# A change to a kernel

A Trainium2 kernel in raw Bass. Each change is traced through the code before it is run; then its result is given, and at the end why.

## The inputs

From the reference program:

~~~python
D_MODEL = 1024
BATCH = 1
SEQ = 128
DEPTH = 2
DEC_BATCH = 1
DEC_SEQ = 2048
PAST_LEN = 128
GRID_W = 64
D_MIX = D_MODEL
BRANCH_W = D_MIX // 4
Q_BLOCK = 128
ROPE_THETA = 10000.0
EPS = 1e-6
MLA_V = 64
MLA_HEADS = BRANCH_W // MLA_V
MLA_NOPE = 64
MLA_ROPE = 32
MLA_QK = MLA_NOPE + MLA_ROPE
MLA_Q_RANK = 192
MLA_KV_RANK = 128
MLA_W = MLA_HEADS * MLA_V
SSD_P = 64
SSD_HEADS = BRANCH_W // SSD_P
SSD_W = SSD_HEADS * SSD_P
SSD_GROUPS = 2
SSD_N = 64
SSD_CONV = 3
SSD_CHUNK = 128
SSD_CONV_CH = SSD_W + 2 * SSD_GROUPS * SSD_N
CF_W = BRANCH_W
CF_K = 31
GQA_HD = 64
GQA_HEADS = BRANCH_W // GQA_HD
GQA_KV_HEADS = 2
GQA_W = GQA_HEADS * GQA_HD
SPLITS = (MLA_Q_RANK, MLA_KV_RANK, MLA_ROPE, MLA_W,
          SSD_CONV_CH, 2 * SSD_HEADS, SSD_W,
          CF_W, CF_W, CF_W,
          GQA_W, GQA_KV_HEADS * GQA_HD, GQA_KV_HEADS * GQA_HD, GQA_W)
IN_W = sum(SPLITS)
kernel_name = 'hybrid_diffusion_mla_ssd_conformer_gqa'
~~~

The reference program's inputs, by name, type and shape:

~~~text
x_prompt: float32 [1, 128, 1024]
x_sample: float32 [1, 2048, 1024]
cache_mla_ckv: float32 [1, 2, 128, 128]
cache_mla_krope: float32 [1, 2, 128, 32]
cache_gqa_k: float32 [1, 2, 128, 2, 64]
cache_gqa_v: float32 [1, 2, 128, 2, 64]
state_ssd: float32 [1, 2, 2, 4, 64, 64]
c: float32 [1, 1024]
c_ctx: float32 [1024]
w_mod: float32 [2, 1024, 3072]
b_mod: float32 [2, 3072]
norm_g: float32 [2, 1024]
w_in: float32 [2, 1024, 2920]
w_out: float32 [2, 1024, 1024]
mla_q_norm_g: float32 [2, 192]
mla_w_uq: float32 [2, 192, 384]
mla_kv_norm_g: float32 [2, 128]
mla_w_ukv: float32 [2, 128, 512]
mla_q_head_g: float32 [2, 96]
mla_k_head_g: float32 [2, 96]
ssd_conv_w: float32 [2, 3, 512]
ssd_conv_b: float32 [2, 512]
ssd_dt_bias: float32 [2, 2, 4]
ssd_a_log: float32 [2, 2, 4]
ssd_d: float32 [2, 4]
ssd_norm_g: float32 [2, 256]
cf_conv_w: float32 [2, 31, 256]
cf_conv_b: float32 [2, 256]
cf_ln_g: float32 [2, 256]
cf_ln_b: float32 [2, 256]
gqa_q_g: float32 [2, 64]
gqa_k_g: float32 [2, 64]
~~~

## The kernel

This version passes the check below. Parts that the changes do not touch are left out, as marked.

~~~python
from contextlib import ExitStack
import numpy as np
import concourse.bass as bass
from concourse import mybir
F32 = mybir.dt.float32
F32R = mybir.dt.float32r
I32 = mybir.dt.int32
ALU = mybir.AluOpType
ACT = mybir.ActivationFunctionType
AX = mybir.AxisListType
P = 128
D = 1024
DC = D // P
DEPTH = 2
LAT = 2048
NLAT = LAT // P
NT = NLAT + 1
CTX = NT - 1
# ... lines 19 to 26 left out
IN_W = 2920
QR, KVR, ROPE, NOPE, QK, HD = 192, 128, 32, 64, 96, 64
# ... lines 29 to 34 left out
        row = np.repeat(np.arange(LAT // GRID_W), GRID_W).astype(np.float32)
# ... lines 36 to 46 left out
START = 1
class Chain:
    def __init__(self, eng, sem, per=0, n=0):
        self.eng, self.sem, self.base, self.per, self.k = eng, sem, n * per if per else 0, per, 0
# ... lines 51 to 54 left out
    def go(self, ins):
        self.k += 1
        ins.then_inc(self.sem, 1)
    def tile(self, n):
        assert self.k in (0, self.per), (self.sem, self.k)
        self.base, self.k = n * self.per, 0
    def end(self):
        assert self.k in (0, self.per), (self.sem, self.k)
class Lagged(Chain):
    def __call__(self, ins):
        self.k += 1
        ins.then_inc(self.sem, 1)
        if self.k > 1:
            self.eng.wait_ge(self.sem, self.base + self.k - 1 + START)
    def settle(self):
        self.eng.wait_ge(self.sem, self.base + self.k + START)
def emit(ins, sem, eng, value):
    ins.then_inc(sem, 1)
    eng.wait_ge(sem, value + START)
def rsqrt_steps(dve, step, y, v, t):
    step(dve.tensor_scalar(y.bitcast(I32), v.bitcast(I32), -0.5, 1597463007.0, ALU.mult, ALU.add))
    for _ in range(3):
        step(dve.scalar_tensor_tensor(t, y, -0.5, y, ALU.mult, ALU.mult))
# ... lines 78 to 83 stand in the diff
    def sb(self, name, shape, dt=F32):
        return self.x.enter_context(self.nc.sbuf_tensor(f"{self.tag}_{name}", shape, dt))
    def ps(self, name, shape):
        return self.x.enter_context(self.nc.psum_tensor(f"{self.tag}_{name}", shape, F32))
# ... lines 88 to 98 stand in the diff
        s = Scope(nc, x, "const")
        made, stored = s.sem("made"), s.sem("stored")
        zeros = s.sb("zeros", [32, 2304])
        block = s.block()
# ... lines 103 to 118 left out
        def _(sp):
            sp.wait_ge(made, 11 + START)
            for h in range(4, NH):
# ... lines 122 to 198 stand in the diff
def rope_steps(pool, step, t1, t2, src, cos, sin):
    h = src.shape[1]
    def over_heads(tab):
        return tab.unsqueeze(1).broadcast_to([P, h, tab.shape[-1]])
    step(pool.tensor_tensor(t1, src, over_heads(cos), ALU.mult))
    q = src.shape[-1] // 4
    for b in range(2):
# ... lines 206 to 216 stand in the diff
        gkv = s.sb("gkv", [P, KVR])
# ... lines 218 to 224 stand in the diff
        junk = s.sb("junk", [P, D])
        pss, pv, pr, ptmp = (s.sb(n, [P, 1]) for n in ("pss", "pv", "pr", "ptmp"))
# ... lines 227 to 253 left out
        XY = s.sb("XY", [P, 4, P + 2 * hx])
# ... lines 255 to 260 left out
        fb = s.sb("fb", [P, 2])
        QST = s.sb("QST", [QK, 4, P])
# ... lines 263 to 269 stand in the diff
                 "st_dt st_v3 st_v st_q st_k st_g st_gd st_xc st_yc st_out act_steps act_pre dve_steps dve_pre "
                 "taps padded hist_ready xy_ready xh_ready xc_ready conv_ready conv_steps act_hist "
                 "pool_steps").split()
        q = {n: s.sem(n) for n in names}
        block = s.block()
        @block.sync
        def _(sp):
# ... lines 277 to 283 left out
            with nc.allow_non_contiguous_dma(reason="broadcast gains"):
                sp.dma_start(wuq[:, :, :], A["mla_w_uq"][l].rearrange("(a p) n -> p a n", a=2)).then_inc(q["small"], 16)
                sp.dma_start(wukv[:, :], A["mla_w_ukv"][l]).then_inc(q["small"], 16)
                sp.dma_start(gq[:, :], A["mla_q_norm_g"][l].partition_broadcast(P)).then_inc(q["small"], 16)
                sp.dma_start(gkv[:, :], A["mla_kv_norm_g"][l].partition_broadcast(P)).then_inc(q["small"], 16)
                for h in range(8):
                    g = A["mla_q_head_g" if h < 4 else "mla_k_head_g"]
                    sp.dma_start(qkg[:, h, :], g[l].partition_broadcast(P)).then_inc(q["small"], 16)
                for h in range(6):
                    g = A["gqa_q_g" if h < 4 else "gqa_k_g"]
                    sp.dma_start(gg[:, h, :], g[l].partition_broadcast(P)).then_inc(q["small"], 16)
            def load_x(m, par):
                if not (isinstance(m, int) and m == 0):
                    sp.wait_ge(q["xn_ready"], m + START)
# ... lines 298 to 308 stand in the diff
                sp.dma_start(cb[:, :], A["ssd_conv_b"][l].rearrange("(f p) -> p f", p=P)).then_inc(q["taps"], 16)
                for f in range(2):
                    sp.dma_start(fw[:, f, :], A["cf_conv_w"][l][:, f * P:(f + 1) * P].rearrange("k p -> p k")).then_inc(q["taps"], 16)
                sp.dma_start(fb[:, :], A["cf_conv_b"][l].rearrange("(f p) -> p f", p=P)).then_inc(q["taps"], 16)
            def store_conv(m, at, width, par):
                sp.wait_ge(q["xc_ready"], m + 1 + START)
                sp.dma_start(S.XC[:, :, bass.ds(at, P + 2 * hx * width)].rearrange("f p t -> p f t"),
# ... lines 316 to 319 left out
            def tile(n, par, last, conv=True):
# ... lines 321 to 323 left out
                sp.dma_start(S.DT[bass.ds(n * P, P), :], E0[:, 352:360]).then_inc(q["st_dt"], 16)
# ... lines 325 to 337 left out
                sp.dma_start(S.G[bass.ds(n * P, P), :], GT[:, :]).then_inc(q["st_gd"], 16)
                if not last:
                    sp.wait_ge(q["qkr_ready"], n + 1 + START)
                    sp.dma_start(rp[:, :], A["rope"][bass.ds((n + 1) * P, P), :]).then_inc(q["rp_loaded"], 16)
# ... lines 342 to 345 left out
            for n, per in (("st_dt", 16), ("st_v3", 32), ("st_v", 16), ("st_q", 16), ("st_k", 16), ("st_g", 96),
                           ("st_gd", 16), ("st_xc", 16), ("st_yc", 16)):
                sp.wait_ge(q[n], per * NT + START)
            sp.wait_ge(q["st_out"], 64 + START)
        @block.scalar
        def _(act):
            step = Chain(act, q["act_steps"], 7)
            def pre(m, par):
                act.wait_ge(q["x_loaded"], (m + 1) * 16 + START)
                emit(act.activation(junk[:, :], xt[par][:, :], ACT.Square, accum_out=pss[:, :]), q["ss_ready"], act, m + 1)
                act.wait_ge(q["r_ready"], m + 1 + START)
# ... lines 357 to 368 stand in the diff
                        emit(ins, q["ht_act"], act, m + 1)
            def tile(n, par, last, conv=True):
# ... lines 371 to 373 left out
                step(act.activation(E0[:, :], b[2][:, 0:360], ACT.Copy))
# ... lines 375 to 425 left out
                for o in range(2):
                    rows = slice(o * HD, (o + 1) * HD)
# ... lines 428 to 450 left out
        def _(dve):
# ... lines 452 to 462 left out
            def conv_x(m, par, width=0):
# ... lines 464 to 469 left out
                for k in (0, 2):
                    for f in range(4):
# ... lines 472 to 474 left out
                        ins = dve.scalar_tensor_tensor(XY[:, f, 0:w_], X[:, f, k:k + w_], cw[:, f, k:k + 1], XY[:, f, 0:w_],
# ... lines 476 to 486 left out
            def conv_g(m, par, taps, width=0):
                X, w_ = TW if width else GW[par], P + 2 * hg * width
                for k in taps:
                    for f in range(2):
# ... lines 491 to 497 left out
                        ins = dve.scalar_tensor_tensor(y, X[:, f, k:k + w_], fw[:, f, k:k + 1], y, ALU.mult, ALU.add)
                        if final:
                            emit(ins, q["conv_ready"], dve, m + 1)
                        else:
                            conv(ins)
            def pre(m, par):
                pst = Chain(dve, q["dve_pre"], RSQRT + 3, m)
                dve.wait_ge(q["ss_ready"], m + 1 + START)
                pst(dve.tensor_scalar(pv[:, :], pss[:, :], 1.0 / D, EPS, ALU.mult, ALU.add))
                rsqrt_steps(dve, lambda i: pst(i) if pst.k < RSQRT else emit(i, q["r_ready"], dve, m + 1),
# ... lines 508 to 520 stand in the diff
                        emit(ins, q["ht_dve"], dve, m + 1)
                pst.end()
            def tile(n, par, last, with_conv=True):
# ... lines 524 to 560 left out
                def rows(a, b_, w_):
# ... lines 562 to 614 left out
        def _(pe):
# ... lines 616 to 622 left out
            def tokens(par, bank, parts):
                at = 0
# ... lines 625 to 636 left out
            def tile(n, par, last):
# ... lines 638 to 649 left out
                pe.transpose(b[7][:, 2 * P:3 * P], ck[:, :], K.ident[:, :]).then_inc(q["s1_done"], 1)
                pe.wait_ge(q["gates_ready"], n + START)
                tokens(par, 4, [(C_G, D_Q), (D_G, IN_W)]).then_inc(q["t2_done"], 1)
# ... lines 653 to 667 left out
                for pair in range(3):
                    mm = pe.transpose(b[5][:, pair * P:(pair + 1) * P],
                                      GR[:, 2 * pair:2 * pair + 2, :].rearrange("p h d -> p (h d)"), K.ident[:, :])
                mm.then_inc(q["s5_done"], 1)
# ... lines 672 to 678 stand in the diff
            tile(CTX, 0, True)
def cache_phase(nc, A, K, S, l):
    with ExitStack() as x:
        s = Scope(nc, x, f"cache{l}")
# ... lines 683 to 697 left out
        pt, pkv, pk, pgk = (s.ps(n, [P, 512]) for n in ("pt", "pkv", "pk", "pgk"))
        loaded, turned, copied, kv_done, sq_ready, kn_ready, kt_done, st_ready, stored, ach, dch = (
            s.sem(n) for n in ("loaded", "turned", "copied", "kv_done", "sq_ready", "kn_ready", "kt_done",
                               "st_ready", "stored", "act_steps", "dve_steps"))
        block = s.block()
# ... lines 703 to 722 left out
        def _(pe):
            pe.wait_ge(loaded, 96 + START)
            pe.transpose(pt[:, 0:P], ck[:, :], K.ident[:, :]).then_inc(turned, 1)
            pe.wait_ge(copied, 1 + START)
            pe.matmul(pkv[:, :], ckT[:, :], wukv[:, :], start=True, stop=True).then_inc(kv_done, 1)
            for h in range(2):
                pe.transpose(pgk[0:HD, h * P:(h + 1) * P], gk[:, h, :], K.ident[:, :])
            pe.wait_ge(kn_ready, 1 + START)
            for h in range(4):
                mm = pe.transpose(pk[0:QK, h * P:(h + 1) * P], KN[:, h, :], K.ident[:, :])
            mm.then_inc(kt_done, 1)
# ... lines 734 to 773 left out
def _scan_prepare(nc, A, K, S, l, dt, dA, Sb, Sp, init):
    with ExitStack() as x:
        s = Scope(nc, x, f"prep{l}")
        n8 = [P, NT, 8]
        bias = s.sb("bias", [P, 8])
# ... lines 779 to 781 left out
        pt = s.ps("pt", [P, 512])
        loaded, zeroed, s_loaded, t_ready, u_ready, ln_ready, turned, dch = (
            s.sem(n) for n in ("loaded", "zeroed", "s_loaded", "t_ready", "u_ready", "ln_ready", "turned", "dve_steps"))
        block = s.block()
        @block.sync
        def _(sp):
            with nc.allow_non_contiguous_dma(reason="narrow rows"):
                sp.dma_start(dt[:, :, :], S.DT.rearrange("(n p) c -> p n c", p=P)).then_inc(loaded, 16)
                sp.dma_start(bias[:, :], A["ssd_dt_bias"][l].rearrange("d h -> (d h)").partition_broadcast(P)).then_inc(loaded, 16)
                sp.dma_start(al[:, :], A["ssd_a_log"][l].rearrange("d h -> (d h)").partition_broadcast(P)).then_inc(loaded, 16)
                sp.wait_ge(zeroed, 1 + START)
                for dr in range(2):
                    for grp in range(2):
                        sp.dma_start(si[:, dr, grp, grp * HD:(grp + 1) * HD],
                                     A["state_ssd"][0, l, dr, 2 * grp:2 * grp + 2].rearrange("h p n -> (h p) n")).then_inc(s_loaded, 16)
        @block.gpsimd
        def _(pool):
            for i in range(2):
                pool.memset(Sb[i][:, :], 0.0)
                pool.memset(Sp[i][:, :], 0.0)
            pool.memset(si[:, :, :, :], 0.0).then_inc(zeroed, 1)
        @block.tensor
        def _(pe):
            pe.wait_ge(s_loaded, 64 + START)
            for i in range(4):
                mm = pe.transpose(pt[:, i * P:(i + 1) * P], si[:, i // 2, i % 2, :], K.ident[:, :])
            mm.then_inc(turned, 1)
        @block.scalar
        def _(act):
            act.wait_ge(t_ready, 1 + START)
            act.activation(t[:, :, :], t[:, :, :], ACT.Exp)
            act.activation(al[:, :], al[:, :], ACT.Exp).then_inc(u_ready, 1)
            act.wait_ge(t_ready, 2 + START)
            act.activation(g[:, :, :], u[:, :, :], ACT.Ln).then_inc(ln_ready, 1)
        @block.vector
        def _(dve):
            step = Chain(dve, dch)
            dve.wait_ge(loaded, 48 + START)
# ... lines 820 to 832 left out
            step(dve.scalar_tensor_tensor(dA[:, :, :], dt[:, :, :], -1.0, al[:, :].unsqueeze(1).broadcast_to(n8),
# ... lines 834 to 841 stand in the diff
    def v(ap, g):
        return ap[g * HD:(g + 1) * HD, 2 * g * HD:(2 * g + 2) * HD].rearrange("p (h d) -> p h d", h=2)
    for g, order in ((0, step.go), (1, step)):
        dec = decay[g * HD:(g + 1) * HD, 2 * g:2 * g + 2].unsqueeze(2).broadcast_to([HD, 2, HD])
# ... lines 846 to 848 left out
def _scan_backward(nc, A, K, S, l, dt, dA, Sb, Sc, init):
    W4 = 4 * HD
    AFTER, BEFORE, UPTO, FROM = range(4)
    with ExitStack() as x:
        s = Scope(nc, x, f"back{l}")
        X = [s.sb(f"X{i}", [P, 3, P]) for i in range(2)]
# ... lines 855 to 858 left out
        pt = [s.ps(f"pt{i}", [P, 512]) for i in range(2)]
        ps = [s.ps(f"ps{i}", [P, 512]) for i in range(2)]
        x_loaded = [s.sem(f"x_loaded{i}") for i in range(2)]
        stored = [s.sem(f"stored{i}") for i in range(2)]
        turned, xt_ready, xw_ready, st_done, s_ready, dch, uch, ach, first = (
            s.sem(n) for n in ("turned", "xt_ready", "xw_ready", "st_done", "s_ready", "dve_steps", "update_steps",
                               "act_steps", "first"))
        block = s.block()
# ... lines 867 to 875 left out
        def _(sp):
            def load(n, par):
                sp.dma_start(X[par][:, :, :], S.XC[0:3, :, bass.ds(conv_at(n, 1), P)].rearrange("f p t -> p f t")).then_inc(x_loaded[par], 16)
            load(CTX, 0)
            def body(k, par, cnt, n, kind):
                if kind == 0:
                    load(NLAT - 1, 1)
                else:
                    sp.wait_ge(s_ready, k + START)
                    sp.dma_start(S.SB[bass.ds(n, 1), :, :].rearrange("n p c -> p (n c)"), Sb[par][:, :]).then_inc(stored[par], 16)
# ... lines 886 to 911 left out
            def body(k, par, cnt, n, n_next, cnt_next):
                if n_next is not None:
                    turn(k + 1, 1 - par, n_next, cnt_next, not is_ctx(n))
                pe.wait_ge(xw_ready, k + 1 + START)
                pe.matmul(ps[par][:, 0:W4], XT[par][:, 2 * P:3 * P], xw[par][:, :, :].rearrange("p h d -> p (h d)"),
                          start=True, stop=True).then_inc(st_done, 1)
# ... lines 918 to 920 left out
        def _(act):
            step = Chain(act, ach, 1)
            def body(k, par, cnt, n, n_next, cnt_next):
                step.tile(k)
                act.wait_ge(turned, k + 1 + START)
                if not is_ctx(n):
                    act.wait_ge(s_ready, k - 1 + START)
                step(act.activation(ex[par][:, :], pt[par][:, 384:392], ACT.Exp))
                emit(act.activation(XT[par][:, :], pt[par][:, 0:384], ACT.Copy), xt_ready, act, k + 1)
            walk(act, body)
# ... lines 931 to 954 left out
def _scan_forward(nc, A, K, S, l, dt, dA, Sp, Sc, init):
    W4 = 4 * HD
    AFTER, BEFORE, UPTO, FROM = range(4)
    with ExitStack() as x:
        s = Scope(nc, x, f"fwd{l}")
        X = [s.sb(f"X{i}", [P, 4, P]) for i in range(2)]
# ... lines 961 to 967 left out
        G = s.sb("G", [P, 2, 2, P])
# ... lines 969 to 977 left out
        pA, pG0, pG1, pF, pR, pY, pO, pT = (s.ps(n, [P, 512]) for n in ("pA", "pG0", "pG1", "pF", "pR", "pY", "pO", "pT"))
        small = s.sem("small")
        loaded = [s.sem(f"loaded{i}") for i in range(2)]
        stored = [s.sem(f"stored{i}") for i in range(2)]
# ... lines 982 to 984 left out
        block = s.block()
# ... lines 986 to 1004 left out
            def load(n, par, ctx=False):
                sp.dma_start(X[par][:, :, :], S.XC[:, :, bass.ds(conv_at(n, 1), P)].rearrange("f p t -> p f t")).then_inc(loaded[par], 16)
                sp.dma_start(Z[par][:, :], S.G[bass.ds(n * P, P), 256:512]).then_inc(loaded[par], 16)
                if not ctx:
                    sp.dma_start(Sp[par][:, W4:2 * W4], S.SB[bass.ds(n, 1), :, :].rearrange("n p c -> p (n c)")).then_inc(loaded[par], 16)
# ... lines 1010 to 1109 left out
        def _(pool):
            def body(k, par, n, cnt_next, cnt):
                pool.wait_ge(q["dts_ready"], k + 1 + START)
                pool.wait_ge(q["seg_done"], k + START)
                for dr, tri in ((0, UPTO), (1, FROM)):
                    emit(pool.tensor_tensor(R[:, dr, :, :], K.tri[:, tri, :].unsqueeze(1).broadcast_to([P, 4, P]),
                                            per_head(dAs[par][:, 4 * dr:4 * dr + 4], P), ALU.mult),
                         q["R_ready"], pool, 2 * k + 1 + dr)
                pool.wait_ge(q["xt_ready"], k + 1 + START)
                pool.wait_ge(q["y_ready"], k + START)
                emit(pool.tensor_tensor(xd[:, :, :], h4(XT[par][:, 0:W4]), per_head(dsk[:, :]), ALU.mult),
                     q["xd_ready"], pool, k + 1)
            pool.wait_ge(small, 16 + START)
            walk(pool, body)
# ... lines 1124 to 1175 left out
def attention_phase(nc, A, K, S, l):
# ... lines 1177 to 1179 left out
    NB = 4
    BODY = 2 * NB
# ... lines 1182 to 1189 left out
    with ExitStack() as x:
# ... lines 1191 to 1206 left out
        p1 = [s.ps(f"p1{i}", [P, 512]) for i in range(2)]
# ... lines 1208 to 1214 left out
        block = s.block()
# ... lines 1216 to 1220 left out
        def _(sp):
            def body(j, final):
                for hb in range(2):
                    for b in range(NB):
                        i = NB * hb + b
                        sp.wait_ge(q["o_ready"], j * BODY + i + 1 + START)
                        sp.dma_start(S.O[b * 512:(b + 1) * 512, bass.ds((j * 2 + hb) * HD, HD)].rearrange("(t p) d -> p t d", p=P),
                                     Ost[b % 2][:, :, :]).then_inc(q[f"stored{b % 2}"], 16)
            walk(sp, body)
            for i in range(2):
                sp.wait_ge(q[f"stored{i}"], 16 * NH * NB // 2 + START)
# ... lines 1232 to 1369 left out
            def load(h, par):
                act.dma_start(kraw[:, :], S.KT[bass.ds(h, 1), :, 0:KEYS].rearrange("h r t -> r (h t)")).then_inc(q["k_loaded"], 16)
                act.dma_start(qraw[:, :], S.QT[bass.ds(h, 1), :, 0:LAT].rearrange("h r t -> r (h t)")).then_inc(q["q_loaded"], 16)
                act.dma_start(V[par][:, :, :], S.V[bass.ds(h, 1), :, 0:NKT, :].rearrange("h p s d -> p (h s d)")).then_inc(q[f"v_loaded{par}"], 16)
# ... lines 1374 to 1411 left out
        def _(dve):
# ... lines 1413 to 1441 left out
            def add(B, i, p):
                sums, pair = acc[i % 2], Pb[p % 3]
                dve.wait_ge(q["exp_done"], B * NPAIR + p + 1 + START)
                if p == 0:
# ... lines 1446 to 1448 left out
                    ins = dve.tensor_tensor(sums[:, :], pair[:, 0:512], pair[:, 512:1024], ALU.add)
                else:
# ... lines 1451 to 1455 left out
                    ins = dve.tensor_tensor(sums[:, :], sums[:, :], pair[:, 0:512], ALU.add)
                emit(ins, q["acc_done"], dve, B * ND + DP.index(p) + 1)
            def body(j, final):
                for i in range(BODY):
                    B = j * BODY + i
                    last = final and i == BODY - 1
# ... lines 1462 to 1483 left out
def context_attention_phase(nc, A, K, S, l):
    with ExitStack() as x:
# ... lines 1486 to 1490 left out
        sums = s.sb("sums", [P, NH])
# ... lines 1492 to 1496 left out
        loaded, s_done, mx_ready, e_ready, t_done, t_ready, pv_done, r_ready, o_ready, stored = (
            s.sem(n) for n in ("loaded", "s_done", "mx_ready", "e_ready", "t_done", "t_ready", "pv_done", "r_ready",
                               "o_ready", "stored"))
        block = s.block()
        @block.sync
        def _(sp):
            sp.dma_start(Q[:, :, :], S.QT[:, :, CTX * P:].rearrange("h r t -> r h t")).then_inc(loaded, 16)
            sp.dma_start(Kt[:, :, :], S.KT[:, :, (CTX + 1) * P:].rearrange("h r t -> r h t")).then_inc(loaded, 16)
            sp.dma_start(V[:, :, :], S.V[:, :, CTX + 1, :].rearrange("h p d -> p h d")).then_inc(loaded, 16)
            sp.wait_ge(o_ready, 1 + START)
            sp.dma_start(S.O[CTX * P:, 0:NH * HD], O[:, :, :].rearrange("p h d -> p (h d)")).then_inc(stored, 16)
            sp.wait_ge(stored, 16 + START)
# ... lines 1509 to 1523 left out
        def _(act):
            act.wait_ge(mx_ready, 1 + START)
            for h in range(NH):
                act.activation(Pr[:, h, :], pS[:, h * P:(h + 1) * P], ACT.Exp, bias=mx[:, h:h + 1],
                               accum_out=sums[:, h:h + 1]).then_inc(e_ready, 1)
            act.wait_ge(t_done, 1 + START)
            act.activation(PT[:, :, :], pT[:, :], ACT.Copy).then_inc(t_ready, 1)
        @block.vector
        def _(dve):
            dve.wait_ge(s_done, 1 + START)
            dve.tensor_reduce(mx[:, :], pS[:, :].rearrange("p (h k) -> p h k", k=P), AX.X, ALU.max, negate=True).then_inc(mx_ready, 1)
            dve.wait_ge(e_ready, NH + START)
            dve.reciprocal(sums[:, :], sums[:, :]).then_inc(r_ready, 1)
            dve.wait_ge(r_ready, 1 + START)
# ... lines 1538 to 1544 stand in the diff
        O = [s.sb(f"O{i}", [P, 768]) for i in range(2)]
        C = [s.sb(f"C{i}", [P, 2, P]) for i in range(2)]
        cst = s.sb("cst", [P, 6])
        mv = s.sb("mv", [P, 2])
        md = s.sb("md", [P, 1])
        vv, rr, tt = (s.sb(n, [P, 2]) for n in ("vv", "rr", "tt"))
        ct, cth, c1, sq = (s.sb(n, [P, 256]) for n in ("ct", "cth", "c1", "sq"))
        ng, lg, lb = (s.sb(n, [P, 256]) for n in ("ng", "lg", "lb"))
        G = [s.sb(f"G{i}", [P, D]) for i in range(2)]
        X = [s.sb(f"X{i}", [P, D]) for i in range(2)]
# ... lines 1555 to 1559 left out
        pY = [s.ps(f"pY{i}", [P, D]) for i in range(2)]
        w_loaded = s.sem("w_loaded")
        loaded = [s.sem(f"loaded{i}") for i in range(2)]
        x_loaded = [s.sem(f"x_loaded{i}") for i in range(2)]
        stored = [s.sem(f"stored{i}") for i in range(2)]
        og_ready, t_done, ot_ready, y_done, y_ready, dch, tch, gains, halved, ct_done, sq_ready, c_ready, cth_ready = (
            s.sem(n) for n in ("og_ready", "t_done", "ot_ready", "y_done", "y_ready", "dve_steps", "scaled", "gains",
                               "halved", "ct_done", "sq_ready", "c_ready", "cth_ready"))
        block = s.block()
# ... lines 1569 to 1574 left out
        def _(sp):
            def load(n, par):
                rows = bass.ds(n * P, P)
                sp.dma_start(C[par][:, :, :], S.YC[:, :, bass.ds(conv_at(n, KW // 2), P)].rearrange("f p t -> p f t")).then_inc(loaded[par], 16)
                sp.dma_start(O[par][:, :], S.O[rows, :]).then_inc(loaded[par], 16)
                sp.dma_start(G[par][:, :], S.G[rows, :]).then_inc(loaded[par], 16)
            def load_x(n, par):
                sp.dma_start(X[par][:, :], xin[bass.ds(n * P, P), :]).then_inc(x_loaded[par], 16)
# ... lines 1583 to 1585 left out
            with nc.allow_non_contiguous_dma(reason="broadcast gains"):
                for t_, src in ((ng, "ssd_norm_g"), (lg, "cf_ln_g"), (lb, "cf_ln_b")):
                    sp.dma_start(t_[:, :], A[src][l].partition_broadcast(P)).then_inc(gains, 16)
            for c in range(DC):
                sp.dma_start(w[:, c, :], A["w_out"][l, c * P:(c + 1) * P, :]).then_inc(w_loaded, 16)
            def body(n, par, load_b, load_xt):
                if load_b:
                    sp.wait_ge(og_ready, n + 1 + START)
                    load(n + 2, par)
                if load_xt:
                    sp.wait_ge(y_ready, n + START)
# ... lines 1597 to 1605 stand in the diff
            sp.wait_ge(stored[0], 16 * (NT + 1) // 2 + START)
            sp.wait_ge(stored[1], 16 * NLAT // 2 + START)
        @block.tensor
        def _(pe):
            def turn_conv(n, par, cnt):
                pe.wait_ge(loaded[par], cnt * 48 + 48 + START)
                pe.wait_ge(ot_ready, (0 if isinstance(n, int) and n < 2 else n - 1) + START)
# ... lines 1613 to 1620 left out
            def body(n, par, cnt, turn_next=True, conv_next=True):
                pe.wait_ge(ot_ready, n + 1 + START)
                pe.wait_ge(tch, (0 if isinstance(n, int) and n < 2 else n - 1) + START)
                for half in range(2):
                    cols = slice(half * 512, (half + 1) * 512)
# ... lines 1626 to 1645 left out
        def _(act):
            def square(n, par, cnt):
                act.wait_ge(loaded[par], cnt * 48 + 48 + START)
                emit(act.activation(sq[:, :], O[par][:, 512:768], ACT.Square, accum_out=vv[:, 0:1]), sq_ready, act, n + 1)
                act.wait_ge(c_ready, n + 1 + START)
                emit(act.activation(cth[:, :], ct[:, :], ACT.Tanh), cth_ready, act, n + 1)
            square(0, 0, 0)
            def body(n, par, j, last):
                act.wait_ge(t_done, n + 1 + START)
                act.wait_ge(y_done, n + START)
                act.activation(oT[par][:, :, :], pT[par][:, :], ACT.Copy).then_inc(ot_ready, 1)
                if not last:
                    square(n + 1, 1 - par, j + par)
            walk(act, body)
        @block.vector
        def _(dve):
# ... lines 1662 to 1666 left out
            def gates(n, par, cnt):
# ... lines 1668 to 1671 left out
                halves_ = cst[:, :].rearrange("p (o c) -> p o c", o=2)
# ... lines 1673 to 1684 left out
                dve.wait_ge(loaded[par], cnt * 48 + 48 + START)
# ... lines 1686 to 1693 left out
            gates(0, 0, 0)
            def body(n, par, j, last):
# ... lines 1696 to 1702 stand in the diff
            walk(dve, body)
INPUTS = {
    "x": (NT * P, D), "cache_mla_ckv": (1, DEPTH, P, KVR), "cache_mla_krope": (1, DEPTH, P, ROPE),
    "cache_gqa_k": (1, DEPTH, P, 2, HD), "cache_gqa_v": (1, DEPTH, P, 2, HD),
    "state_ssd": (1, DEPTH, 2, 4, HD, HD), "c": (1, D), "c_ctx": (D,), "w_mod": (DEPTH, D, 3 * D),
    "b_mod": (DEPTH, 3 * D), "norm_g": (DEPTH, D), "w_in": (DEPTH, D, IN_W), "w_out": (DEPTH, D, D),
# ... lines 1709 to 1715 left out
OUTPUTS = {
    "y": (NT * P, D), "new_mla_ckv": (1, DEPTH, P, KVR), "new_mla_krope": (1, DEPTH, P, ROPE),
    "new_gqa_k": (1, DEPTH, P, 2, HD), "new_gqa_v": (1, DEPTH, P, 2, HD),
    "new_state_ssd": (1, DEPTH, 2, 4, HD, HD),
}
class Scratch:
# ... lines 1722 to 1729 stand in the diff
        self.G = dram("G", NT * P, D)
        self.DT = dram("DT", NT * P, 8)
        self.XC = dram("XC", 4, P, NT * P + 2)
        self.YC = dram("YC", 2, P, NT * P + 2 * (KW // 2))
        self.SB = dram("SB", NT, P, 256)
        self.O = dram("O", NT * P, 768)
        self.X1 = dram("X1", NT * P, D)
class Persistent:
    def __init__(self, nc, x):
        def sb(name, shape):
            return x.enter_context(nc.sbuf_tensor(name, shape, F32))
        self.ident = sb("ident", [P, P])
# ... lines 1742 to 1759 stand in the diff
                scan_phase(nc, A, K, S, l)
# ... lines 1761 to 1768 stand in the diff
    arrays = {n: np.asarray(inputs[n]) for n in INPUTS if n not in ("x", "rope")}
    arrays["x"] = np.concatenate([np.asarray(inputs["x_sample"])[0], np.asarray(inputs["x_prompt"])[0]], 0)
    arrays["rope"] = rope_table()
    nc = bacc.Bacc("TRN2", target_bir_lowering=False, num_devices=1)
    A, feeds = {}, {}
    for n, shape in INPUTS.items():
        A[n] = nc.dram_tensor(f"in_{n}", shape, F32, kind="ExternalInput").ap()
        feeds[f"in_{n}"] = np.ascontiguousarray(arrays[n])
    for n, shape in OUTPUTS.items():
        A[n] = nc.dram_tensor(f"out_{n}", shape, F32, kind="ExternalOutput").ap()
# ... lines 1779 to 1782 left out
~~~

## The check

Each version is built for the chip and then run in the instruction-level simulator with its race detector on. The run must end, and the outputs must be finite and agree with the reference within bounds. A version can fail by a data race, a semaphore race, a deadlock, NaN or inf, wrong values, a read of memory that it has not written, or a refusal by the build. The simulator fills memory that was never written with NaN and refuses most reads of bytes that still belong to an earlier tile.

## Change 1, to the kernel above

~~~diff
--- before.py
+++ after.py
@@ -78,6 +78,8 @@
         step(dve.tensor_tensor(t, t, v, ALU.mult))
         step(dve.scalar_tensor_tensor(y, t, 1.5, y, ALU.add, ALU.mult))
 RSQRT = 10
+def is_ctx(n):
+    return isinstance(n, int) and n == CTX
 class Scope:
     def __init__(self, nc, x, tag):
         self.nc, self.x, self.tag, self.sems = nc, x, tag, []
@@ -88,11 +90,13 @@
     def sem(self, name):
         self.sems.append(self.x.enter_context(self.nc.semaphore(f"{self.tag}_{name}")))
         return self.sems[-1]
-    def block(self):
+    def start(self):
         for sem in self.sems:
             self.nc.gpsimd.sem_clear(sem)
             self.nc.gpsimd.sem_inc(sem, START)
         self.nc.all_engine_barrier()
+    def block(self):
+        self.start()
         return self.x.enter_context(self.nc.Block())
 def constants_phase(nc, K, S):
     with ExitStack() as x:
@@ -122,77 +126,103 @@
                 sp.dma_start(S.QT[h, HD:QK, :], zeros[:, 0:NT * P]).then_inc(stored, 16)
                 sp.dma_start(S.KT[h, HD:QK, :], zeros[:, 0:NSLOT * P]).then_inc(stored, 16)
             sp.wait_ge(stored, 16 * 8 + START)
-def modulation_phase(nc, A, K, S, l):
+def modulation_phase(nc, A, K, S, w_in, w_in_loaded):
+    RING, NB = 4, 6
     with ExitStack() as x:
-        s = Scope(nc, x, f"mod{l}")
-        w = s.sb("w", [P, DC, 3 * D])
+        s = Scope(nc, x, "mod")
+        w = [s.sb(f"w{i}", [P, 3 * D]) for i in range(RING)]
         cc = s.sb("cc", [P, 2, DC])
         th = s.sb("th", [P, 2, DC])
         sc = s.sb("sc", [P, 2, DC])
-        scb = s.sb("scb", [P, 2, DC, P])
-        bm = s.sb("bm", [P, 2 * DC])
-        ng = s.sb("ng", [P, DC])
-        gb = s.sb("gb", [P, D])
-        out = s.sb("out", [P, 2, 2 * DC])
-        pm = s.ps("pm", [P, 2 * DC, 2])
-        pg = [s.ps(f"pg{i}", [P, 512]) for i in range(4)]
-        small, wl, tanhed, silued, mods, gates, dch, kept, stored = (
-            s.sem(n) for n in ("small", "wl", "tanhed", "silued", "mods", "gates", "dch", "kept", "stored"))
+        bias = s.sb("bias", [HD + 2, DEPTH, NB // 2, 512])
+        rows = s.sb("rows", [HD + 2, DEPTH, NB // 2, 512])
+        ng = s.sb("ng", [P, DEPTH, DC])
+        sel = s.sb("sel", [HD + 2, 2, P])
+        pm = [[s.ps(f"pm{l}{i}", [P, 512]) for i in range(NB // 2)] for l in range(DEPTH)]
+        pt = s.ps("pt", [P, 2 * DC, 2])
+        pg = s.ps("pg", [P, 512])
+        small, cond, tanhed, silued, rowed, turned, kept, spread, gated, dch = (
+            s.sem(n) for n in ("small", "cond", "tanhed", "silued", "rowed", "turned", "kept", "spread", "gated", "dch"))
+        loaded = [s.sem(f"loaded{i}") for i in range(RING)]
+        used = s.sem("used")
         block = s.block()
+        halves_ = [(HD * h, HD * h + 2) for h in range(2)]
         @block.sync
         def _(sp):
+            def load(i):
+                sp.dma_start(w[i % RING][:, :], A["w_mod"][i // DC, (i % DC) * P:(i % DC + 1) * P, :]).then_inc(loaded[i % RING], 16)
             with nc.allow_non_contiguous_dma(reason="small vectors, channels on partitions"):
-                sp.dma_start(cc[:, 0, :], A["c"][0].rearrange("(c p) -> p c", p=P)).then_inc(small, 16)
-                sp.dma_start(cc[:, 1, :], A["c_ctx"].rearrange("(c p) -> p c", p=P)).then_inc(small, 16)
-                sp.dma_start(bm[:, :], A["b_mod"][l, 0:2 * D].rearrange("(c p) -> p c", p=P)).then_inc(small, 16)
-                sp.dma_start(ng[:, :], A["norm_g"][l].rearrange("(c p) -> p c", p=P)).then_inc(small, 16)
-                sp.dma_start(gb[:, :], A["b_mod"][l, 2 * D:3 * D].partition_broadcast(P)).then_inc(small, 16)
-                for c in range(DC):
-                    sp.dma_start(w[:, c, :], A["w_mod"][l, c * P:(c + 1) * P, :]).then_inc(wl, 16)
-                sp.wait_ge(kept, 1 + START)
-                for n in range(NT):
-                    sp.dma_start(S.MOD[n], out[:, 1 if n == CTX else 0, :]).then_inc(stored, 16)
-                sp.wait_ge(stored, 16 * NT + START)
+                sp.dma_start(cc[:, 0, :], A["c"][0].rearrange("(c p) -> p c", p=P)).then_inc(cond, 16)
+                sp.dma_start(cc[:, 1, :], A["c_ctx"].rearrange("(c p) -> p c", p=P)).then_inc(cond, 16)
+                for i in range(RING):
+                    load(i)
+                for l in range(DEPTH):
+                    sp.dma_start(ng[:, l, :], A["norm_g"][l].rearrange("(c p) -> p c", p=P)).then_inc(small, 16)
+                    for h, (p0, p1) in enumerate(halves_):
+                        src = A["b_mod"][l].rearrange("(i h n) -> i h n", h=2, n=512)[:, h, :]
+                        sp.dma_start(bias[p0:p1, l, :, :], src.partition_broadcast(2)).then_inc(small, 16)
+            for i in range(RING, DEPTH * DC):
+                sp.wait_ge(used, i - RING + 1 + START)
+                load(i)
+            for c in range(DC):
+                sp.dma_start(w_in[:, c, :], A["w_in"][0, c * P:(c + 1) * P, :]).then_inc(w_in_loaded, 16)
+        @block.tensor
+        def _(pe):
+            pe.wait_ge(silued, 1 + START)
+            for i in range(DEPTH * DC):
+                l, c = divmod(i, DC)
+                pe.wait_ge(loaded[i % RING], 16 * (i // RING + 1) + START)
+                for blk in range(NB):
+                    p0, p1 = halves_[blk % 2]
+                    mm = pe.matmul(pm[l][blk // 2][p0:p1, :], sc[:, :, c], w[i % RING][:, 512 * blk:512 * (blk + 1)],
+                                   start=(c == 0), stop=(c == DC - 1))
+                mm.then_inc(used, 1)
+            for l in range(DEPTH):
+                pe.wait_ge(rowed, l + 1 + START)
+                if l:
+                    pe.wait_ge(kept, l + START)
+                for m in range(2 * DC):
+                    blk, at = divmod(m * P, 512)
+                    p0, p1 = halves_[blk % 2]
+                    mm = pe.matmul(pt[:, m, :], rows[p0:p1, l, blk // 2, at:at + P], K.ident[p0:p1, p0:p1], start=True, stop=True)
+                mm.then_inc(turned, 1)
+                for k in range(2):
+                    for h, (p0, p1) in enumerate(halves_):
+                        pe.wait_ge(gated, 4 * l + 2 * k + h + START)
+                        pe.matmul(pg[:, :], sel[p0:p1, k, :], rows[p0:p1, l, 2, :], start=True, stop=True).then_inc(spread, 1)
         @block.scalar
         def _(act):
-            act.wait_ge(small, 80 + START)
+            act.wait_ge(cond, 32 + START)
             act.activation(th[:, :, :], cc[:, :, :], ACT.Tanh, scale=0.5).then_inc(tanhed, 1)
+            for i in range(4 * DEPTH):
+                act.wait_ge(spread, i + 1 + START)
+                l, k, h = i // 4, i // 2 % 2, i % 2
+                act.activation(K.gate[:, 2 * l + k, 512 * h:512 * (h + 1)], pg[:, :], ACT.Copy).then_inc(gated, 1)
         @block.vector
         def _(dve):
             step = Chain(dve, dch)
             dve.wait_ge(tanhed, 1 + START)
             step(dve.scalar_tensor_tensor(sc[:, :, :], th[:, :, :], 1.0, cc[:, :, :], ALU.add, ALU.mult))
-            step(dve.tensor_scalar(sc[:, :, :], sc[:, :, :], 0.5, None, ALU.mult))
-            for k in range(2):
-                ins = dve.tensor_copy(scb[:, k, :, :], sc[:, k, :].unsqueeze(2).broadcast_to([P, DC, P]))
-                emit(ins, silued, dve, k + 1)
-            dve.wait_ge(mods, 1 + START)
-            for k in range(2):
-                step(dve.tensor_tensor(out[:, k, DC:2 * DC], pm[:, 0:DC, k], bm[:, 0:DC], ALU.add))
-                step(dve.tensor_tensor(out[:, k, 0:DC], pm[:, DC:2 * DC, k], bm[:, DC:2 * DC], ALU.add))
-                step(dve.scalar_tensor_tensor(out[:, k, 0:DC], out[:, k, 0:DC], 1.0, ng[:, :], ALU.add, ALU.mult))
-            dve.wait_ge(gates, 1 + START)
-            for k in range(2):
-                for j in range(2):
-                    cols = slice(512 * j, 512 * (j + 1))
-                    step(dve.tensor_tensor(K.gate[:, k, cols], pg[2 * k + j][:, :], gb[:, cols], ALU.add))
-            dve.nop().then_inc(kept, 1)
-        @block.tensor
-        def _(pe):
-            pe.wait_ge(silued, 2 + START)
-            pe.wait_ge(wl, 16 * DC + START)
-            for m in range(2 * DC):
-                for c in range(DC):
-                    mm = pe.matmul(pm[:, m, :], w[:, c, m * P:(m + 1) * P], sc[:, :, c],
-                                   start=(c == 0), stop=(c == DC - 1))
-            mm.then_inc(mods, 1)
-            for k in range(2):
-                for j in range(2):
-                    for c in range(DC):
-                        mm = pe.matmul(pg[2 * k + j][:, :], scb[:, k, c, :],
-                                       w[:, c, 2 * D + 512 * j:2 * D + 512 * (j + 1)],
-                                       start=(c == 0), stop=(c == DC - 1))
-            mm.then_inc(gates, 1)
+            emit(dve.tensor_scalar(sc[:, :, :], sc[:, :, :], 0.5, None, ALU.mult), silued, dve, 1)
+            for p0, p1 in halves_:
+                step(dve.tensor_copy(sel[p0:p1, :, :], K.ident[p0:p1, p0:p1].unsqueeze(2).broadcast_to([2, 2, P])))
+            dve.wait_ge(small, 16 * 3 * DEPTH + START)
+            for l in range(DEPTH):
+                dve.wait_ge(used, DC * (l + 1) + START)
+                for p0, p1 in halves_:
+                    for i in range(NB // 2):
+                        ins = dve.tensor_tensor(rows[p0:p1, l, i, :], pm[l][i][p0:p1, :], bias[p0:p1, l, i, :], ALU.add)
+                        if i < NB // 2 - 1 or p0 == 0:
+                            step(ins)
+                emit(ins, rowed, dve, l + 1)
+            for l in range(DEPTH):
+                dve.wait_ge(turned, l + 1 + START)
+                for k in range(2):
+                    step(dve.tensor_copy(K.mod[:, l, k, DC:2 * DC], pt[:, 0:DC, k]))
+                    ins = dve.scalar_tensor_tensor(K.mod[:, l, k, 0:DC], pt[:, DC:2 * DC, k], 1.0, ng[:, l, :], ALU.add, ALU.mult)
+                    if k == 0:
+                        step(ins)
+                emit(ins, kept, dve, l + 1)
 def halves(ap, b):
     q = ap.shape[-1] // 4
     return ap.rearrange("p h (a b q) -> p h a b q", a=2, b=2, q=q)[:, :, :, b, :]
@@ -206,11 +236,15 @@
         sb = sin.rearrange("p (a b q) -> p a b q", a=2, b=2, q=q)[:, :, b, :]
         step(pool.tensor_tensor(halves(t2, b), halves(src, 1 - b), sb.unsqueeze(1).broadcast_to([P, h, 2, q]),
                                 ALU.mult))
-def projection_phase(nc, A, K, S, l, xin):
+def input_weights(nc, x, l):
+    s = Scope(nc, x, f"w_in{l}")
+    w, loaded = s.sb("w", [P, DC, IN_W]), s.sem("loaded")
+    s.start()
+    return w, loaded
+def projection_phase(nc, A, K, S, l, xin, w, w_loaded):
     hx, hg = 1, KW // 2
     with ExitStack() as x:
         s = Scope(nc, x, f"proj{l}")
-        w = s.sb("w", [P, DC, IN_W])
         wuq = s.sb("wuq", [QK, 2, 4 * QK])
         wukv = s.sb("wukv", [P, 4 * P])
         gq = s.sb("gq", [P, QR])
@@ -218,7 +252,6 @@
         qkg = s.sb("qkg", [P, 8, QK])
         gg = s.sb("gg", [P, 6, HD])
         xt = [s.sb(f"xt{i}", [P, D]) for i in range(2)]
-        md = [s.sb(f"md{i}", [P, 2 * DC]) for i in range(2)]
         rp = s.sb("rp", [P, RT])
         xn = s.sb("xn", [P, D])
         hT = [s.sb(f"hT{i}", [P, DC, P]) for i in range(2)]
@@ -263,7 +296,7 @@
         KST = s.sb("KST", [QK, 4, P])
         GST = s.sb("GST", [P, 3, P])
         b = [s.ps(f"b{i}", [P, 512]) for i in range(8)]
-        names = ("w_loaded small x_loaded md_loaded rp_loaded gains ss_ready r_ready xn_ready xT_done ht_act ht_dve "
+        names = ("small x_loaded rp_loaded gains ss_ready r_ready xn_ready xT_done ht_act ht_dve "
                  "t0_done t1_done t2_done t3_done s1_done s2_done s3_done s5_done f0_done f1_done e0_ready e3_ready "
                  "th1_ready th2_ready th3_ready qlck_ready lt_ready sq_ready qk_ready qkr_ready gn_ready gr_ready "
                  "gate1_ready gates_ready fb_ready fg_ready qst_ready kst_ready gst_ready "
@@ -298,11 +331,8 @@
                     sp.wait_ge(q["ht_act"], m + START)
                     sp.wait_ge(q["ht_dve"], m + START)
                 sp.dma_start(xt[par][:, :], xin[bass.ds(m * P, P), :]).then_inc(q["x_loaded"], 16)
-                sp.dma_start(md[par][:, :], S.MODR[bass.ds(m * P, P), :]).then_inc(q["md_loaded"], 16)
             load_x(0, 0)
             sp.dma_start(rp[:, :], A["rope"][0:P, :]).then_inc(q["rp_loaded"], 16)
-            for c in range(DC):
-                sp.dma_start(w[:, c, :], A["w_in"][l, c * P:(c + 1) * P, :]).then_inc(q["w_loaded"], 16)
             with nc.allow_non_contiguous_dma(reason="taps, channels on partitions"):
                 for f in range(4):
                     sp.dma_start(cw[:, f, :], A["ssd_conv_w"][l][:, f * P:(f + 1) * P].rearrange("k p -> p k")).then_inc(q["taps"], 16)
@@ -357,12 +387,12 @@
                 act.wait_ge(q["xT_done"], m + START)
                 emit(act.activation(xn[:, :], xt[par][:, :], ACT.Copy, scale=pr[:, :]), q["xn_ready"], act, m + 1)
             def evac_hT(m, par):
+                md = K.mod[:, l, 1 if is_ctx(m) else 0, :]
                 act.wait_ge(q["xT_done"], m + 1 + START)
-                act.wait_ge(q["md_loaded"], (m + 1) * 16 + START)
                 pst = Chain(act, q["act_pre"], 3, m)
                 for c in range(4):
                     ins = act.activation(hT[par][:, c, :], b[0][:, c * P:(c + 1) * P], ACT.Identity,
-                                         scale=md[par][:, c:c + 1], bias=md[par][:, DC + c:DC + c + 1])
+                                         scale=md[:, c:c + 1], bias=md[:, DC + c:DC + c + 1])
                     if c < 3:
                         pst(ins)
                     else:
@@ -508,13 +538,13 @@
                             pr[:, :], pv[:, :], ptmp[:, :])
                 assert pst.k == RSQRT
             def evac_hT(m, par):
+                md = K.mod[:, l, 1 if is_ctx(m) else 0, :]
                 pst = Chain(dve, q["dve_pre"], RSQRT + 3, m)
                 pst.k = RSQRT
                 dve.wait_ge(q["xT_done"], m + 1 + START)
-                dve.wait_ge(q["md_loaded"], (m + 1) * 16 + START)
                 for c in range(4, 8):
                     ins = dve.tensor_scalar(hT[par][:, c, :], b[1][:, (c - 4) * P:(c - 3) * P],
-                                            md[par][:, c:c + 1], md[par][:, DC + c:DC + c + 1], ALU.mult, ALU.add)
+                                            md[:, c:c + 1], md[:, DC + c:DC + c + 1], ALU.mult, ALU.add)
                     if c < 7:
                         pst(ins)
                     else:
@@ -672,7 +702,7 @@
             pe.wait_ge(q["xn_ready"], 1 + START)
             xT(0)
             pe.wait_ge(q["small"], 16 * 18 + START)
-            pe.wait_ge(q["w_loaded"], 16 * DC + START)
+            pe.wait_ge(w_loaded, 16 * DC + START)
             with pe.Fori(0, NLAT // 2) as j:
                 for u in range(2):
                     tile(j * 2 + u, u, False)
@@ -834,8 +864,6 @@
                                           ALU.mult, ALU.mult))
             dve.wait_ge(turned, 1 + START)
             step(dve.tensor_copy(init[:, :, :], pt[:, :]))
-def is_ctx(n):
-    return isinstance(n, int) and n == CTX
 def conv_at(n, half):
     return LAT + 2 * half if is_ctx(n) else n * P + half
 def state_update(dve, step, last, new, old, decay, made):
@@ -1538,7 +1566,7 @@
             dve.wait_ge(pv_done, 1 + START)
             dve.tensor_tensor(O[:, :, :], pO[:, :].rearrange("p (h d) -> p h d", d=HD),
                               sums[:, :].unsqueeze(2).broadcast_to([P, NH, HD]), ALU.mult).then_inc(o_ready, 1)
-def output_phase(nc, A, K, S, l, xin, xout):
+def output_phase(nc, A, K, S, l, xin, xout, w_in=None, w_in_loaded=None):
     with ExitStack() as x:
         s = Scope(nc, x, f"out{l}")
         w = s.sb("w", [P, DC, D])
@@ -1597,9 +1625,14 @@
                     load_x(n + 1, 1 - par)
                 sp.wait_ge(y_ready, n + 1 + START)
                 sp.dma_start(xout[bass.ds(n * P, P), :], Y[par][:, :]).then_inc(stored[par], 16)
-            with sp.Fori(0, NLAT // 2 - 1) as j:
+            body(0, 0, True, True)
+            body(1, 1, True, True)
+            if w_in is not None:
+                for c in range(DC):
+                    sp.dma_start(w_in[:, c, :], A["w_in"][l + 1, c * P:(c + 1) * P, :]).then_inc(w_in_loaded, 16)
+            with sp.Fori(0, NLAT // 2 - 2) as j:
                 for u in range(2):
-                    body(j * 2 + u, u, True, True)
+                    body(j * 2 + (u + 2), u, True, True)
             body(NLAT - 2, 0, True, True)
             body(NLAT - 1, 1, False, True)
             body(CTX, 0, False, False)
@@ -1696,7 +1729,7 @@
                 if not last:
                     gates(n + 1, 1 - par, j + par)
                 dve.wait_ge(y_done, n + 1 + START)
-                emit(dve.tensor_tensor(t[:, :], pY[par][:, :], K.gate[:, 1 if last else 0, :], ALU.mult), tch, dve, n + 1)
+                emit(dve.tensor_tensor(t[:, :], pY[par][:, :], K.gate[:, 2 * l + (1 if last else 0), :], ALU.mult), tch, dve, n + 1)
                 dve.wait_ge(x_loaded[par], j * 16 + 16 + START)
                 dve.wait_ge(stored[par], j * 16 + START)
                 emit(dve.tensor_tensor(Y[par][:, :], X[par][:, :], t[:, :], ALU.add), y_ready, dve, n + 1)
@@ -1722,8 +1755,6 @@
     def __init__(self, nc, kind):
         def dram(name, *shape):
             return nc.dram_tensor(f"scratch_{name}", shape, F32, kind=kind).ap()
-        self.MODR = dram("MODR", NT * P, 2 * DC)
-        self.MOD = self.MODR.rearrange("(n p) c -> n p c", p=P)
         self.QT = dram("QT", NH, QK, NT * P)
         self.KT = dram("KT", NH, QK, NSLOT * P)
         self.V = dram("V", NH, P, NSLOT, HD)
@@ -1742,18 +1773,22 @@
         self.ident2 = sb("ident2", [P, HD])
         self.ones = sb("ones", [P, P])
         self.tri = sb("tri", [P, 4, P])
-        self.gate = sb("gate", [P, 2, D])
+        self.mod = sb("mod", [P, DEPTH, 2, 2 * DC])
+        self.gate = sb("gate", [P, 2 * DEPTH, D])
 def build(nc, A, phases="pksao", kind="Internal", layers=DEPTH):
     S = Scratch(nc, kind)
     with ExitStack() as x:
         K = Persistent(nc, x)
         constants_phase(nc, K, S)
+        weights = ExitStack()
         for l in range(layers):
             xin = A["x"] if l == 0 else S.X1
             xout = A["y"] if l == DEPTH - 1 else S.X1
-            modulation_phase(nc, A, K, S, l)
-            if "p" in phases:
-                projection_phase(nc, A, K, S, l, xin)
+            if l == 0:
+                w_in, w_in_loaded = input_weights(nc, weights, l)
+                modulation_phase(nc, A, K, S, w_in, w_in_loaded)
+            projection_phase(nc, A, K, S, l, xin, w_in, w_in_loaded)
+            weights.close()
             if "k" in phases:
                 cache_phase(nc, A, K, S, l)
             if "s" in phases:
@@ -1761,8 +1796,12 @@
             if "a" in phases:
                 attention_phase(nc, A, K, S, l)
                 context_attention_phase(nc, A, K, S, l)
-            if "o" in phases:
+            if l + 1 < layers:
+                w_in, w_in_loaded = input_weights(nc, weights, l + 1)
+                output_phase(nc, A, K, S, l, xin, xout, w_in, w_in_loaded)
+            else:
                 output_phase(nc, A, K, S, l, xin, xout)
+        weights.close()
 def kernel(**inputs):
     import concourse.bacc as bacc
     from concourse.bass_utils import run_bass_kernel_spmd
~~~

### Trace

1. Hunks in order.
 - `is_ctx` moves up the file.
 - `Scope.block` is split into `start` (clear, inc, barrier) and `block`.
 - `modulation_phase` is rewritten: SBUF ring `w` of 4, `bias`, `rows`, `ng`, `sel`; PSUM `pm` 2x3, `pt`, `pg`; semaphores `small`, `cond`, `tanhed`, `silued`, `rowed`, `turned`, `kept`, `spread`, `gated`, `dch`, `used`, `loaded0..3`. It also loads layer 0's `w_in`.
 - `input_weights` is new. `projection_phase` takes `w, w_loaded` and loses its own `w`, `md`, `md_loaded`, `w_loaded`.
 - Both `evac_hT` read `K.mod[:, l, 1 if is_ctx(m) else 0, :]`.
 - `output_phase` peels tiles 0 and 1 on SP and loads the next `w_in`; its gate index becomes `2 * l + ...`.
 - `MODR`/`MOD` go; `K.mod` is added and `K.gate` doubles; `build` holds an `ExitStack` named `weights`.

2. Ring of `w`. `load(0..3)` go to slots 0..3. PE at i=0 waits `loaded[0]` 16, runs six matmuls, and the last one increments `used`. SP at i=4 waits `used` 1 and reloads slot 0; PE at i=4 waits `loaded[0]` 32. At i=15, SP waits `used` 12 (step 11 done, slot 3) and PE waits `loaded[3]` 64. Could two DMAs share one count? No: the second on a slot is issued only after PE consumed the first. The Trainium skill's TensorE page says matmuls start and complete in program order, so the increment on the sixth covers the other five reads.

3. Counts. `cond` gets 2x16=32, awaited as 32. `small` gets per layer one `ng` and two `bias` DMAs, 6x16=96, awaited as `16 * 3 * DEPTH` = 96. `used` ends at 16, and DVE waits 8 then 16. All three agree.

4. PSUM in modulation. Six `pm`, `pt` and `pg` make 8 banks if the 128-byte `pt` takes a whole bank. The old phase put a `pm` of the same size ahead of four full-bank `pg`, whose 512-column matmuls had to stay within a bank, so whole-bank placement is implied. Eight fit exactly.

5. Accumulation in `pm`. `pm[l][0]` holds blk 0 at partitions 0:2 and blk 1 at 64:66, both open over c=0..7. Does the start of blk 1 clear blk 0? The Trainium skill's PSUM page bounds the cleared region to the quadrants written: quadrant 0 versus quadrant 2. The groups are independent. DVE reads `pm[0]` after `used` 8 while PE writes `pm[1]`, in different banks.

6. Row mapping. Block blk is columns 512*blk; `(i h n)` gives i=blk//2, h=blk%2, the same as `pm[l][blk // 2][halves_[blk % 2]]`. For m=0..15, `divmod(m*P, 512)` yields blk 0..3: shift is m 0..7, scale 8..15. `K.mod[..., DC:2*DC]` takes m 0..7 and `[..., 0:DC]` takes (scale+1)*ng, as the old `out` did. Gate is i=2. `sel[p, k, :]` is ident(p,k), so the product with `rows` spreads row k to 128 partitions. Both operands start at 0 or at 64, which is legal.

7. Written before read. `sc` precedes `silued`. `sel` is written by `step` before `rowed`, which PE awaits. `rows`: five `step`s and one `emit` per layer; the condition leaves only p0=64, i=2 for the `emit`. No partition other than 0:2 and 64:66 of `bias`, `rows` or `sel` is read.

8. `pt` and `pg` reuse. PE at l=1 waits `kept` 1, after DVE's four reads of `pt`. `pg`: the gated waits are 0,1,2,3 then 4..7; ACT's copy i follows `spread` i+1 and increments `gated`. Strict alternation closes this. The last `gated` increment has no wait inside the phase; whether the block's exit orders it is builder behaviour not printed. The barrier in the following phase's `start` stands between, and `K.gate` is read only phases later.

9. Could the `pt` matmuls collide with each other? m=3 reads partitions 0:2 and m=4 reads 64:66, different row tiles, and both write bank `pt` over all quadrants with no wait between. The skill's PSUM page warns that different row tiles writing one bank x quadrant at the same time can raise a collision, or give silently wrong sums at 1-2 columns; here N=2. That is a real hazard on silicon. Whether the simulator's detector models two writes of one engine is not shown; PE order covers ordinary ordering. It stays an open risk.

10. Lifetime of `w_in`. Layer 0: allocated before modulation, whose scope closes first, then projection's scope, then `weights.close()`: stack order. Layer 1: allocated after the attention phases, before output's scope, and closed after projection. Its semaphore is cleared in `start` before any DMA and is in no later scope's `sems`. Eight DMAs give 128; PE waits `w_loaded` for 16*8+START ahead of its tiles. Before that only `xT(0)` runs, using no weights.

11. Space. `w_in` is 8*2920*4 = 93440 bytes. Modulation: 49152+12288+12288+1024 plus under 1 KiB, plus persistent tensors of about 20 KiB (gate 16384, tri 2048, ident 512, ones 512, ident2 256, mod 256): about 190000, fits. Output: printed tensors are about 64600, plus 93440 and 19968 is about 178000, leaving about 35000 for the hidden lines 1555 to 1559 (oT, Y, t and similar, about 28 KiB expected). Projection grows by 8192+256-128 = 8320 bytes; its total cannot be formed.

12. Output loop on SP. Before: tiles 0..13 in the loop. Now 0, 1, then j=0..5 gives 2..13 via `j * 2 + (u + 2)`, then 14, 15, 16. `load(n + 2)` at n=14 still gets integer 16. Parity is kept. The `w_in` region belonged to earlier phases behind barriers, so DMAs there meet no reader.

13. Removed `md_loaded` waits guarded only `md`. Its replacement `K.mod` is written in modulation before the phase boundary. Layers index `l`, and both are filled at l=0.

14. Does `is_ctx(m)` hold for the context tile? If `evac_hT(16)` were called as n+1 from a loop variable, it would be False and the context tile would take the sample's modulation. The ACT and DVE loops that call it are left out (lines 436 to 450 and 562 to 614). Both tile functions carry a conv flag, which suggests a peeled first tile, and then perhaps a peeled tile 15 giving integer 16. PE's own 0..15 loop does not use `is_ctx`. Undecided by printed lines.

15. Gate index: `2 * l + k` written by ACT matches the read `2 * l + (1 if last else 0)`.

16. Weighing. No printed line yields a certain fault. The riskiest new access is the context tile's `K.mod` read, with wrong values if its loop is not peeled; next are the row tiles sharing `pt`, and space. The new `pt` traffic against DVE is closed by `pe.wait_ge(kept, l + START)`, and the weight prefetch by `pe.wait_ge(w_loaded, 16 * DC + START)`. The forecast is a pass, with moderate confidence.

Verdict before the run: it passes the check (chance of passing: 68 in 100).

### Result

The version failed with a data race.

~~~text
PsumBankConflict: PSUM bank conflict (core 0): PE WRITE(mod_pt) and the earlier PE WRITE(mod_pt) both use PSUM bank 6, partitions 0-31, and nothing orders them: the earlier instruction is PE instruction #100 and engine PE is only synchronized with PE instructions through #72. PSUM collision: two Tensor Engine matmuls from different row tiles (stationary operands at SBUF partitions 0 and 64, tiling mode 32x128) write the same PSUM bank quadrant (partitions 0-127 and 0-127) without ordering. The PE array runs different row tiles of one tiling mode concurrently; on trn2 this is NRT error 1004 (PSUM_COLLISION) at 4 or more fp32 columns per matmul and silently wrong sums at 1-2 columns.
Prior Instruction I-340 :  PE Matmult out=[dt.float32@mod_pt_set+6:[[32, 128], [1, 2]]] in=[dt.float32@ident_set:[[128, 2], [1, 2]], dt.float32@mod_rows_set+384:[[3072, 2], [1, 128]]] start_tensor_calc=True stop_tensor_calc=True tile_size=(32, 128) tile_position=(0, 0) 
Current Instruction I-341 :  PE Matmult out=[dt.float32@mod_pt_set+8:[[32, 128], [1, 2]]] in=[dt.float32@ident_set+8256:[[128, 2], [1, 2]], dt.float32@mod_rows_set+196608:[[3072, 2], [1, 128]]] start_tensor_calc=True stop_tensor_calc=True tile_size=(32, 128) tile_position=(64, 0) 
~~~

## Trying a fix

Step 9 found this fault: instructions I-340 and I-341 are m=3 and m=4, row tiles 0 and 64, with 2 columns each into `mod_pt` (bank 6). PE must wait for its own completed matmuls at every change of row tile; `pg` already has this through `gated`.

~~~diff
--- before.py
+++ after.py
@@ -185,6 +185,9 @@
                     blk, at = divmod(m * P, 512)
                     p0, p1 = halves_[blk % 2]
+                    if blk and at == 0:
+                        pe.wait_ge(turned, 4 * l + blk + START)
                     mm = pe.matmul(pt[:, m, :], rows[p0:p1, l, blk // 2, at:at + P], K.ident[p0:p1, p0:p1], start=True, stop=True)
-                mm.then_inc(turned, 1)
+                    if at == 512 - P:
+                        mm.then_inc(turned, 1)
                 for k in range(2):
                     for h, (p0, p1) in enumerate(halves_):
@@ -217,5 +220,5 @@
                 emit(ins, rowed, dve, l + 1)
             for l in range(DEPTH):
-                dve.wait_ge(turned, l + 1 + START)
+                dve.wait_ge(turned, 4 * (l + 1) + START)
                 for k in range(2):
                     step(dve.tensor_copy(K.mod[:, l, k, DC:2 * DC], pt[:, 0:DC, k]))
~~~

Each layer now raises `turned` four times, on m=3, 7, 11 and 15, and PE waits at m=4, 8 and 12. The change of layer is closed by `kept`. DVE awaits 4 and 8, and increments 5 to 8 come after `kept`, so no count is ambiguous. No space is added. Still open are the context tile's `is_ctx(m)` in left-out callers and the unawaited last `gated`. These keep the chance moderate. Chance of passing: 80 in 100.

The patched version passed the check.

The run confirms the cure on the simulator; the patched version was not run on a chip. The open risks in the forecast did not show. The "must" and "every" in "PE must wait for its own completed matmuls at every change of row tile" go too far: from m=15 to the first `pg` matmul the bank changes too, and separate banks for the two halves of `rows` would need no such wait. This phase already takes all eight banks (step 4), so that form would have to free or reuse one.

## Why change 1 failed

The rule that decides the case is in the Trainium skill's PSUM page: software must order two TensorE writes from different row tiles of one tiling mode into one bank and quadrant. Queue order is not enough. Before the change, modulation's matmuls took both operands over all 128 partitions, so no row tile changed.

On a chip the results could come out silently wrong. The page reports error 1004 at 4 or more columns and silently wrong sums at 1-2. This kernel on a chip: not run.

The trace in hindsight. Step 9 found the exact pair and the right rule. It then wrote "PE order covers ordinary ordering" and "It stays an open risk". Program order was treated as a possible defence, although the rule it had just cited exists because row tiles run concurrently despite that order. Printed code settled it: one destination `pt`, stationary slices starting at 0 and 64, and no `wait_ge` inside the m loop.

Step 16 then played the finding down. It said "No printed line yields a certain fault", ranked the unseen context-tile loop as riskiest with the row tiles sharing `pt` only next, and offered `pe.wait_ge(kept, l + START)`, which stands before the m loop and orders nothing inside it.

The recounts of `used`, `small`, `gated` and the eight banks hold. Step 14's doubt about `is_ctx` concerns lines the repair does not touch, and the patched version passes.

To carry over. When matmuls of one queue take their operands from different row tiles (start partitions 0, 32, 64 or 96), list the stationary start partition and the output bank and quadrants of each. Two writes from different row tiles of one tiling mode into the same bank and quadrant need a wait on completion or an explicit drain between them, even within one TensorE queue and even when they are not consecutive. Writes to separate banks do not.
